# Start-up of the first feed-forward half: warm-up count, load order and queues, and the first group of gate/up products

A Trainium2 kernel in Tile, reviewed for correctness before it was run.

## The reference

~~~python
import math
import jax, jax.numpy as jnp
from jax import lax
import numpy as np
D_MODEL = 1024
BATCH = 1
SEQ = 512
DEPTH = 1
D_MIX = D_MODEL
HGRN_W = D_MIX // 2
CONV_W = D_MIX - HGRN_W
HGRN_HEADS = 4
HGRN_DV = HGRN_W // HGRN_HEADS
HGRN_DK = 128
HGRN_F = HGRN_HEADS * HGRN_DK
CONV_GROUPS = 8
CONV_K = 3
CHUNK = 64
MEM_LEN = 256
MEM_HEADS = 4
MEM_HD = D_MODEL // MEM_HEADS
D_FF = int(math.ceil(8 * D_MODEL / 3 / 256) * 256)
EPS = 1e-6
IN_COLS = 3 * HGRN_F // HGRN_F * 0 + HGRN_F + HGRN_F + HGRN_W + HGRN_W + 3 * CONV_W
kernel_name = "hybrid_hgrn2_shortconv_macaron_memxattn"
def rms_norm(x, g):
    xf = x.astype(jnp.float32)
    y = xf * lax.rsqrt(jnp.mean(xf * xf, axis=-1, keepdims=True) + EPS)
    return (y * g.astype(jnp.float32)).astype(x.dtype)
def swiglu(h, w_gate, w_up, w_down):
    return (jax.nn.silu(h @ w_gate) * (h @ w_up)) @ w_down
def hgrn2_chunkwise(q, k, v, logf):
    b_, s_, h_, dk = q.shape
    dv = v.shape[-1]
    n = s_ // CHUNK
    def to_chunks(t):
        return t.astype(jnp.float32).reshape(b_, n, CHUNK, h_, t.shape[-1]).transpose(1, 0, 3, 2, 4)
    qc, kc, vc, lc = to_chunks(q), to_chunks(k), to_chunks(v), to_chunks(logf)
    bc = jnp.cumsum(lc, axis=-2)
    causal = jnp.tril(jnp.ones((CHUNK, CHUNK), dtype=bool))[None, None, :, :, None]
    def step(state, inp):
        qi, ki, vi, bi = inp
        diff = bi[:, :, :, None, :] - bi[:, :, None, :, :]
        decay = jnp.exp(jnp.where(causal, diff, -jnp.inf))
        scores = jnp.einsum('bhtk,bhsk,bhtsk->bhts', qi, ki, decay)
        o = jnp.einsum('bhts,bhsv->bhtv', scores, vi) + \
            jnp.einsum('bhtk,bhkv->bhtv', qi * jnp.exp(bi), state)
        b_last = bi[:, :, -1:, :]
        new_state = jnp.exp(b_last[:, :, 0, :])[..., None] * state + \
            jnp.einsum('bhsk,bhsv->bhkv', ki * jnp.exp(b_last - bi), vi)
        return new_state, o
    s0 = jnp.zeros((b_, h_, dk, dv), jnp.float32)
    _, o = lax.scan(step, s0, (qc, kc, vc, bc))
    return o.transpose(1, 0, 3, 2, 4).reshape(b_, s_, h_, dv)
def causal_depthwise_conv(u, w):
    s_ = u.shape[1]
    up = jnp.pad(u, ((0, 0), (CONV_K - 1, 0), (0, 0)))
    return sum(w[:, j] * up[:, j:j + s_, :] for j in range(CONV_K))
def setup_inputs(seed: int = 0) -> dict:
    key = jax.random.key(seed)
    ks = jax.random.split(key, 24)
    L = DEPTH
    def w(k, shape, fan_in):
        return jax.random.normal(k, shape, jnp.float32) * fan_in ** -0.5
    def gain(k, shape):
        return 1.0 + 0.02 * jax.random.normal(k, shape, jnp.float32)
    return {
        "x": jax.random.normal(ks[0], (BATCH, SEQ, D_MODEL), jnp.float32),
        "mem": jax.random.normal(ks[1], (BATCH, MEM_LEN, D_MODEL), jnp.float32),
        "ffn1_norm": gain(ks[2], (L, D_MODEL)),
        "ffn1_gate": w(ks[3], (L, D_MODEL, D_FF), D_MODEL),
        "ffn1_up": w(ks[4], (L, D_MODEL, D_FF), D_MODEL),
        "ffn1_down": w(ks[5], (L, D_FF, D_MODEL), D_FF),
        "mix_norm": gain(ks[6], (L, D_MODEL)),
        "w_in": w(ks[7], (L, D_MODEL, IN_COLS), D_MODEL),
        "lb_param": 0.1 * jax.random.normal(ks[8], (L + 1, HGRN_F), jnp.float32),
        "hgrn_out_norm": gain(ks[9], (L, HGRN_W)),
        "conv_w": w(ks[10], (L, CONV_W, CONV_K), CONV_K),
        "w_out": w(ks[11], (L, D_MIX, D_MODEL), D_MIX),
        "xattn_norm": gain(ks[12], (L, D_MODEL)),
        "mem_norm": gain(ks[13], (L, D_MODEL)),
        "w_q_mem": w(ks[14], (L, D_MODEL, D_MODEL), D_MODEL),
        "w_kv_mem": w(ks[15], (L, D_MODEL, 2 * D_MODEL), D_MODEL),
        "w_o_mem": w(ks[16], (L, D_MODEL, D_MODEL), D_MODEL),
        "ffn2_norm": gain(ks[17], (L, D_MODEL)),
        "ffn2_gate": w(ks[18], (L, D_MODEL, D_FF), D_MODEL),
        "ffn2_up": w(ks[19], (L, D_MODEL, D_FF), D_MODEL),
        "ffn2_down": w(ks[20], (L, D_FF, D_MODEL), D_FF),
        "final_norm": gain(ks[21], (D_MODEL,)),
    }
def reference(x, mem, ffn1_norm, ffn1_gate, ffn1_up, ffn1_down, mix_norm, w_in,
              lb_param, hgrn_out_norm, conv_w, w_out, xattn_norm, mem_norm,
              w_q_mem, w_kv_mem, w_o_mem, ffn2_norm, ffn2_gate, ffn2_up,
              ffn2_down, final_norm):
    b_, s_, _ = x.shape
    lb_all = jnp.cumsum(jax.nn.softmax(lb_param.astype(jnp.float32), axis=0), axis=0)
    for l in range(DEPTH):
        x = x + 0.5 * swiglu(rms_norm(x, ffn1_norm[l]), ffn1_gate[l], ffn1_up[l], ffn1_down[l])
        h = rms_norm(x, mix_norm[l])
        z = h @ w_in[l]
        o1 = HGRN_F; o2 = o1 + HGRN_F; o3 = o2 + HGRN_W; o4 = o3 + HGRN_W
        o5 = o4 + CONV_W; o6 = o5 + CONV_W
        zq, zf, zi, zg = z[..., :o1], z[..., o1:o2], z[..., o2:o3], z[..., o3:o4]
        zb, zc, zu = z[..., o4:o5], z[..., o5:o6], z[..., o6:]
        lb = lb_all[l]
        f = lb + (1.0 - lb) * jax.nn.sigmoid(zf.astype(jnp.float32))
        logf = jnp.log(f)
        kk = 1.0 - f
        q = jax.nn.silu(zq.astype(jnp.float32)) * HGRN_DK ** -0.5
        shp_k = (b_, s_, HGRN_HEADS, HGRN_DK)
        o_h = hgrn2_chunkwise(q.reshape(shp_k), kk.reshape(shp_k),
                              zi.reshape(b_, s_, HGRN_HEADS, HGRN_DV), logf.reshape(shp_k))
        g_h = hgrn_out_norm[l].astype(jnp.float32).reshape(HGRN_HEADS, HGRN_DV)
        o_h = o_h * lax.rsqrt(jnp.mean(o_h * o_h, axis=-1, keepdims=True) + EPS) * g_h
        y_hgrn = (o_h.reshape(b_, s_, HGRN_W) * jax.nn.silu(zg.astype(jnp.float32))).astype(x.dtype)
        y_conv = zb * causal_depthwise_conv(zc * zu, conv_w[l])
        x = x + jnp.concatenate([y_hgrn, y_conv.astype(x.dtype)], axis=-1) @ w_out[l]
        hq = rms_norm(x, xattn_norm[l])
        mn = rms_norm(mem, mem_norm[l])
        qm = (hq @ w_q_mem[l]).reshape(b_, s_, MEM_HEADS, MEM_HD)
        kv = mn @ w_kv_mem[l]
        km = kv[..., :D_MODEL].reshape(b_, MEM_LEN, MEM_HEADS, MEM_HD)
        vm = kv[..., D_MODEL:].reshape(b_, MEM_LEN, MEM_HEADS, MEM_HD)
        sc = jnp.einsum('bshd,bmhd->bhsm', qm.astype(jnp.float32), km.astype(jnp.float32)) * MEM_HD ** -0.5
        p = jax.nn.softmax(sc, axis=-1)
        att = jnp.einsum('bhsm,bmhd->bshd', p, vm.astype(jnp.float32)).astype(x.dtype)
        x = x + att.reshape(b_, s_, D_MODEL) @ w_o_mem[l]
        x = x + 0.5 * swiglu(rms_norm(x, ffn2_norm[l]), ffn2_gate[l], ffn2_up[l], ffn2_down[l])
    return rms_norm(x, final_norm)
_drawn_inputs = setup_inputs
def setup_inputs(seed=0):
    import zlib
    import numpy as np
    out = dict(_drawn_inputs(seed))
    spreads = {}
    factors = {'ffn1_norm': 5.09,
     'lb_param': 8.0,
     'hgrn_out_norm': 8.0,
     'xattn_norm': 8.0,
     'mem_norm': 8.0,
     'ffn2_norm': 8.0,
     'final_norm': 2.744}
    for name, (base, spread) in spreads.items():
        noise = np.random.default_rng([zlib.crc32(name.encode()), seed]).standard_normal(out[name].shape)
        drawn = base * np.exp(spread * noise) if base else spread * noise
        out[name] = __import__('jax').numpy.asarray(drawn.astype(out[name].dtype))
    for name, factor in factors.items():
        out[name] = (out[name] * factor).astype(out[name].dtype)
    return out
~~~

## The kernel before

This version passed the check below.

Parts that the change does not touch are left out, as marked.

~~~python
import math
from contextlib import ExitStack
import concourse.bass as bass
import concourse.tile as tile
from concourse import mybir
from concourse._compat import with_exitstack
F32 = mybir.dt.float32
F32R = mybir.dt.float32r
U8 = mybir.dt.uint8
AF = mybir.ActivationFunctionType
ALU = mybir.AluOpType
AX = mybir.AxisListType
P = 128
D = 1024
S = 512
MEM = 256
FF = 2816
KT = D // P
FT = FF // P
NH = 4
TT = S // P
MT = MEM // P
MH = 4
EPS = 1e-6
QSCALE = 128 ** -0.5
SCSCALE = (D // MH) ** -0.5
LEVELS = [1, 2, 4, 8, 16, 32, 64]
V_FFN1, V_MIX, V_XATT, V_MEM, V_FFN2, V_FIN = 0, 8, 16, 24, 32, 40
V_HG, V_CONV, V_LB = 48, 52, 64
NV = 72
@with_exitstack
def decoder_layer(ctx: ExitStack, tc: tile.TileContext, xT, memT, vecs, masks, ident_d,
                  w1, w1d, w_in, w_i, w_out, w_q, w_k, w_v, w_o, w2, w2d, gfin, out):
    nc = tc.nc
    const = ctx.enter_context(tc.tile_pool(name="const", bufs=1))
    xpool = ctx.enter_context(tc.tile_pool(name="xpool", bufs=KT))
    wpool = ctx.enter_context(tc.tile_pool(name="wpool", bufs=3))
    tmp = ctx.enter_context(tc.tile_pool(name="tmp", bufs=2))
    sm = ctx.enter_context(tc.tile_pool(name="sm", bufs=2))
    psp = ctx.enter_context(tc.tile_pool(name="psp", bufs=8, space=bass.MemoryType.PSUM))
    def bank(name):
        return psp.tile([P, 512], F32, tag="ps", name=name)
    def r32(ap):
        return ap.bitcast(F32)
    inv_d = const.tile([P, 1], F32, name="inv_d")
    nc.vector.memset(inv_d, 1.0 / D)
    ones = const.tile([P, P], F32, name="ones")
    nc.vector.memset(ones, 1.0)
    mhalf = const.tile([P, 16], F32, name="mhalf")
    nc.vector.memset(mhalf, -0.5)
    ones_r = const.tile([P, P], F32R, name="ones_r")
    nc.vector.tensor_copy(ones_r, ones)
    early = const.tile([P, 1], F32, name="early")
    nc.scalar.activation(early, mhalf[:, :1], AF.Silu)
    warm = bank("warm")
    for i in range(13):
        nc.tensor.matmul(warm[:, :P], lhsT=ones, rhs=ones, start=True, stop=True)
    vec = const.tile([P, V_LB], F32, name="vec")
    nc.scalar.dma_start(vec, vecs[:, :V_LB])
    ident = const.tile([P, P], F32, name="ident")
    msk = const.tile([P, len(LEVELS), 2, 64], U8, name="msk")
    lbv_w = const.tile([P, 32], F32, name="lbv")
    lbv = lbv_w[:, :2 * NH].rearrange("p (r h) -> p r h", r=2)
    xall = xpool.tile([P, KT, S], F32, tag="x", name="xall", bufs=1)
    x = [xall[:, k] for k in range(KT)]
    n_unit = [0]
    def weights(src, shape):
        raw, hi, lo, load, split = weight_steps(src, shape)
        load(0, shape[0])
        split(0, shape[0])
        return hi, lo
    def weight_steps(src, shape):
        n = n_unit[0]
        n_unit[0] += 1
        raw = wpool.tile([P, 1024], F32, tag="raw", name=f"raw{n}")
        hi, lo = (wpool.tile([P, 1024], F32R, tag=t, name=f"{t}{n}") for t in ("whi", "wlo"))
        a, b = shape
        w = a * b
        def load(k0, k1, queue=nc.sync):
            c = slice(k0 * b, k1 * b)
            if len(src.shape) == 3:
                queue.dma_start(raw[:, c].rearrange("p (a b) -> p a b", a=src.shape[1]), src)
            else:
                queue.dma_start(raw[:, c], src[:, c])
        def split(k0, k1):
            c = slice(k0 * b, k1 * b)
            nc.scalar.activation(hi[:, c], raw[:, c], AF.Copy)
            nc.vector.tensor_tensor(lo[:, c], raw[:, c], r32(hi[:, c]), ALU.subtract)
        v = lambda t: t[:, :w].rearrange("p (a b) -> p a b", b=b)
        return raw, v(hi), v(lo), load, split
    def mm3(out, wh, wl, xh, xl, first, last):
        nc.tensor.matmul(out, lhsT=wh, rhs=xh, start=first, stop=False)
        nc.tensor.matmul(out, lhsT=wh, rhs=xl, start=False, stop=False)
        nc.tensor.matmul(out, lhsT=wl, rhs=xh, start=False, stop=last)
    def split_x(t, gcol, hi, lo):
        g = vec[:, gcol:gcol + 1]
        nc.scalar.activation(hi, t, AF.Copy, scale=g)
        nc.vector.scalar_tensor_tensor(lo, t, g, r32(hi), op0=ALU.mult, op1=ALU.subtract)
    class Norm:
        def __init__(self, name, n):
            self.name, self.n, self.acc = name, n, None
        def add(self, t):
            sq = tmp.tile([P, self.n], F32, tag="sq", name=f"sq_{self.name}")
            nc.scalar.activation(sq, t, AF.Square)
            if self.acc is None:
                self.acc = sm.tile([P, self.n], F32, tag=f"acc{self.n}", name=f"acc_{self.name}", bufs=1)
                nc.vector.tensor_copy(self.acc, sq)
            else:
                nc.vector.tensor_tensor(self.acc, self.acc, sq, ALU.add)
        def tokens(self):
            nt = self.n // P
            ps = bank(f"psn_{self.name}")
            for c in range(nt):
                nc.tensor.matmul(ps[:, c:c + 1], lhsT=self.acc[:, c * P:(c + 1) * P], rhs=inv_d,
                                 start=True, stop=True)
            rs = sm.tile([P, nt], F32, tag="rs", name=f"rs_{self.name}")
            nc.vector.tensor_scalar(rs, ps[:, :nt], EPS, None, op0=ALU.add)
            rst = sm.tile([P, nt], F32, tag="rst", name=f"rst_{self.name}")
            nc.gpsimd.tensor_tensor(rst, rs, mhalf[:, :nt], ALU.pow)
            hi = sm.tile([P, nt], F32R, tag="rsh", name=f"rsh_{self.name}")
            nc.vector.tensor_copy(hi, rst)
            lo = sm.tile([P, nt], F32, tag="rsl", name=f"rsl_{self.name}")
            nc.vector.tensor_tensor(lo, rst, r32(hi), ALU.subtract)
            self.dg = []
            for n, part in enumerate((r32(hi), lo)):
                dg = tmp.tile([P, nt, P], F32R, tag="t2", name=f"dg{n}_{self.name}")
                nc.vector.tensor_tensor(dg, ident.unsqueeze(1).broadcast_to([P, nt, P]),
                                        part.unsqueeze(2).broadcast_to([P, nt, P]), ALU.mult)
                self.dg.append(dg.rearrange("p c t -> p (c t)"))
            return rst
        def rows(self):
            ps = bank(f"psb_{self.name}")
            for n in range(2):
                nc.tensor.matmul(ps[:, :self.n], lhsT=ones_r, rhs=self.dg[n], start=n == 0, stop=n == 1)
            bc = sm.tile([P, self.n], F32, tag=f"rsb{self.n}", name=f"rsb_{self.name}", bufs=1)
            nc.scalar.activation(bc, ps[:, :self.n], AF.Copy)
            return bc
    def new_split(tag, pool, name, n=S, bufs=KT):
        return (pool.tile([P, n], F32R, tag=tag + "h", name=name + "h", bufs=bufs),
                pool.tile([P, n], F32R, tag=tag + "l", name=name + "l", bufs=bufs))
    def prepare(gcol, name):
        norm = Norm(name, S)
        out = []
        def tile_done(k):
            hi, lo = new_split("x", xpool, f"x_{name}{k}")
            split_x(x[k], gcol + k, hi, lo)
            norm.add(x[k])
            out.append((hi, lo))
        return norm, out, tile_done
    def residual(ps, k, scale):
        nc.vector.scalar_tensor_tensor(x[k], ps, scale, x[k], op0=ALU.mult, op1=ALU.add)
    CLASSIC = 4
    PARTS = ((0, 4), (4, 10), (10, 16), (16, FT))
    class Half:
        def __init__(self, name, hp, xs, norm, wgu, gcol):
            self.name, self.hp, self.xs, self.norm, self.wgu, self.gcol = name, hp, xs, norm, wgu, gcol
            self.hid = {}
        def hidden(self, m):
            n, i = m // 2, m % 2
            if n not in self.hid:
                self.hid[n] = tuple(self.hp.tile([P, 2, S], F32R, tag=t, name=f"{t}_{self.name}{n}", bufs=4)
                                    for t in ("ah", "al"))
            return tuple(t[:, i] for t in self.hid[n])
        def product(self, m, j):
            wh, wl = weights(self.wgu[m, j], (KT, P))
            p = bank(f"ps_{self.name}{m}_{j}")
            for k in range(KT):
                mm3(p, wh[:, k], wl[:, k], self.xs[k][0], self.xs[k][1], k == 0, k == KT - 1)
            return p
        def finish(self, m, ps):
            bc = self.bc
            t = tmp.tile([P, S], F32, tag="t0", name=f"t_{self.name}{m}")
            nc.vector.tensor_tensor(t, ps[0], bc, ALU.mult)
            nc.scalar.activation(t, t, AF.Silu)
            u = tmp.tile([P, S], F32, tag="t1", name=f"u_{self.name}{m}")
# ... lines 176 to 180 left out
        def quad(self, key, n, src):
            own = key in ("a11", "q1", "n2")
            pool, tag, bufs = (self.hp, "s" + key, 2) if own else (xpool, "x", KT)
            hi, lo = (pool.tile([P, 2, 256], F32R, tag=tag + t, name=f"{key}{t}_{self.name}{n}", bufs=bufs)
                      for t in "hl")
            nc.scalar.activation(hi, src, AF.Copy)
            nc.vector.tensor_tensor(lo, src, r32(hi), ALU.subtract)
            self.q.setdefault(key, []).append((hi, lo))
        def inputs_steps(self):
            name, hp = self.name, self.hp
            self.q, later = {}, []
            sub = lambda o, a, b: nc.vector.tensor_tensor(o, a, b, ALU.subtract)
# ... lines 193 to 195 left out
            raw = lambda key: hp.tile([P, 2, S], F32, tag="raw", name=f"{key}_{name}", bufs=6)
            self.tx = [hp.tile([P, 2, S], F32, tag=t, name=f"x{t}_{name}", bufs=4) for t in ("ah", "al")]
            tmps = [(raw(f"xa{n}"), raw(f"qn{n}")) for n in range(2)]
            self.tc = [raw(f"c{n}") for n in range(2)]
            steps = []
            for n in range(2):
                xb, comb = self.tx[n], self.tc[n]
# ... lines 203 to 214 left out
                def three(n=n, xb=xb, comb=comb, xa=xa, n2=n2):
                    sub(comb[:, :, :256], xa[:, :, :256], xa[:, :, 256:])
                    nc.vector.tensor_tensor(comb[:, :, 256:], xb[:, :, :256], n2, ALU.add)
                    self.quad("n2", n, n2)
                steps += [one, two, three]
            for key in ("a12", "d3", "a22", "q4"):
                for n in range(2):
                    t = (self.tx if key[0] == "a" else self.tc)[n]
                    h = t[:, :, :256] if key in ("a12", "d3") else t[:, :, 256:]
                    later.append(lambda key=key, n=n, h=h: self.quad(key, n, h))
            return steps, later
        def load(self, m):
            def tile(key):
                return self.hp.tile([P, 2, 512], F32, tag="raw", name=f"{key}_{self.name}{m}", bufs=6)
            def src(j, h):
                return self.wgu[m:m + 2, j, :, h * 512:(h + 1) * 512].rearrange("m p c -> p m c")
            b11, t1, b22, b21, t3 = (tile(k) for k in ("b11", "t1", "b22", "b21", "t3"))
            nc.sync.dma_start(b11, src(0, 0))
            nc.sync.dma_start(t1, src(0, 0))
            nc.gpsimd.dma_start(t1, src(1, 0), accum_op=ALU.add)
            nc.sync.dma_start(b22, src(1, 1))
            nc.sync.dma_start(b21, src(0, 1))
            nc.gpsimd.dma_start(t3, src(1, 0))
            nc.gpsimd.dma_start(t3, src(1, 1), accum_op=ALU.add)
            return dict(b11=b11, t1=t1, b22=b22, b21=b21, t3=t3)
        def unit(self, raw):
            n = n_unit[0]
            n_unit[0] += 1
            hi, lo = (wpool.tile([P, 2, 512], F32R, tag=t, name=f"{t}{n}") for t in ("whi", "wlo"))
            nc.scalar.activation(hi, raw, AF.Copy)
            nc.vector.tensor_tensor(lo, raw, r32(hi), ALU.subtract)
            return hi, lo
        def seven(self, m):
            name, hp = self.name, self.hp
            st = {}
            add = lambda o, a, b: nc.vector.tensor_tensor(o, a, b, ALU.add)
            sub = lambda o, a, b: nc.vector.tensor_tensor(o, a, b, ALU.subtract)
            def room(key):
                st[key] = bank(f"ps{key}_{name}{m}").rearrange("p (m t) -> p m t", m=2)
            def multiply(key, raw, quad, first):
                wh, wl = self.unit(raw)
                for i in range(2):
                    for k in range(4):
                        hi, lo = (t[:, k % 2] for t in self.q[quad][k // 2])
                        w = slice(k * P, (k + 1) * P)
                        o = st[key][:, i]
                        for n, (a, b) in enumerate(((wh, hi), (wh, lo), (wl, hi))):
                            nc.tensor.matmul(o, lhsT=a[:, i, w], rhs=b,
                                             start=first and i == 0 and k == 0 and n == 0,
                                             stop=k == 3 and n == 2, skip_group_check=True)
            def side(key):
                t = hp.tile([P, 2, 256], F32, tag=key, name=f"{key}_{name}{m}", bufs=1)
                nc.scalar.activation(t, st["A"], AF.Copy)
                st[key] = t
            def p1():
                st["raw"] = self.load(m)
                room("A")
                multiply("A", st["raw"]["b11"], "a11", True)
                side("s1")
            def p5():
                room("D")
                multiply("D", st["raw"]["t1"], "q1", True)
            def r6():
                raw = st["raw"]
                add(raw["t1"], raw["t1"], raw["b22"])
                multiply("A", raw["t1"], "n2", False)
                side("sV")
            def p2():
                room("B")
                multiply("B", st["raw"]["b21"], "a12", True)
                st["g"] = hp.tile([P, 2, S], F32, tag="g", name=f"g_{name}{m}", bufs=1)
                add(st["g"][:, :, :256], st["B"], st["s1"])
                nc.scalar.activation(st["g"][:, :, :256], st["g"][:, :, :256], AF.Silu)
            def r7():
                multiply("A", st["raw"]["t3"], "d3", False)
                side("s3")
                st["u"] = hp.tile([P, 2, S], F32, tag="u", name=f"u_{name}{m}", bufs=1)
                sub(st["u"][:, :, 256:], st["D"], st["s3"])
            def p4():
                raw = st["raw"]
                add(raw["b21"], raw["b21"], raw["t1"])
                multiply("A", raw["b21"], "a22", False)
                nc.scalar.activation(st["g"][:, :, 256:], st["A"], AF.Silu)
            def p3():
                multiply("D", st["raw"]["b22"], "q4", False)
                u = st["u"]
                sub(u[:, :, :256], st["D"], st["sV"])
                nc.vector.tensor_tensor(u, u, st["g"], ALU.mult)
                self.hidden(m)
                hi, lo = self.hid[m // 2]
                nc.scalar.activation(hi, u, AF.Copy)
                nc.vector.tensor_tensor(lo, u, r32(hi), ALU.subtract)
            return p1, p5, r6, p2, r7, p4, p3
        def run(self, first, begin, down, fill, last):
            p0, p1 = first() if first else ([self.product(0, 0), self.product(0, 1)], [self.product(1, 0)])
            p1.append(self.product(1, 1))
            self.norm.tokens()
            p2 = [self.product(2, 0)]
            self.bc = self.norm.rows()
            p2.append(self.product(2, 1))
            steps, later = self.inputs_steps()
            self.finish(0, p0)
            self.finish(1, p1)
            steps.pop(0)()
            p3 = [self.product(3, 0), self.product(3, 1)]
            self.finish(2, p2)
            steps.pop(0)()
            begin(steps + later, lambda: self.finish(3, p3))
            before = None
            for m in range(CLASSIC, FT, 2):
                p1, p5, r6, p2, r7, p4, p3 = self.seven(m)
                p1()
                if before:
                    for s in before:
                        s()
                p5()
                r6()
                part = [q for q, (a, b) in enumerate(PARTS) if b == m and m > CLASSIC]
                if part:
                    down(part[0])
# ... lines 335 to 340 left out
            last()
    def down_pairs(half, name, src, cut, steps, finish):
        k1 = PARTS[0][1]
        unit = lambda d: weights(src(d), src(d).shape[1:])
        units = [unit(0), unit(2)]
        finish()
        for d in range(0, KT, 2):
            wh, wl = units[d // 2]
            ps = [bank(f"psd_{name}0_{d + i}") for i in range(2)]
            for ks in (range(k1 - 1), range(k1 - 1, k1)):
                for i in range(2):
                    for k in ks:
                        hi, lo = half.hidden(k)
                        a, c = cut(i, k)
                        mm3(ps[i], wh[:, a, c], wl[:, a, c], hi, lo, k == 0, k == k1 - 1)
            if d < 4:
                units.append(unit(d + 4))
            for i in range(2):
                residual(ps[i], d + i, 0.5)
            for _ in range(3):
                if steps:
                    steps.pop(0)()
        for s in steps:
            s()
    def down_tile(half, name, d, part, src):
        k0, k1 = PARTS[part]
        wh, wl = weights(src(d, k0, k1), (k1 - k0, P))
        p = bank(f"psd_{name}{part}_{d}")
        for k in range(k0, k1):
            hi, lo = half.hidden(k)
            mm3(p, wh[:, k - k0], wl[:, k - k0], hi, lo, k == k0, k == k1 - 1)
        residual(p, d, 0.5)
    norm, xs, _ = prepare(V_FFN1, "f1")
    def first_tile():
        units = [weight_steps(w1[m, j], (KT, P)) for m, j in ((0, 0), (0, 1), (1, 0))]
        ps = [bank(f"ps_f1_{n}") for n in range(3)]
        queues = (nc.sync, nc.scalar, nc.gpsimd)
        def load(k0, k1):
            for u, queue in zip(units, queues):
                u[3](k0, k1, queue)
        nc.sync.dma_start(x[0], xT[:, 0])
        load(0, 1)
        nc.sync.dma_start(x[1], xT[:, 1])
        load(1, 3)
        nc.sync.dma_start(xall[:, 2:4], xT[:, 2:4])
        load(3, 8)
        nc.sync.dma_start(xall[:, 4:6], xT[:, 4:6])
        nc.sync.dma_start(xall[:, 6:8], xT[:, 6:8])
        cuts = [0, 1, 3, 8]
        for k0, k1 in zip(cuts, cuts[1:]):
            for k in range(k0, k1):
                hi, lo = new_split("x", xpool, f"x_f1{k}")
                split_x(x[k], V_FFN1 + k, hi, lo)
                xs.append((hi, lo))
                if k == k0:
                    for u in units:
                        u[4](k0, k1)
                for j in range(3):
                    mm3(ps[j], units[j][1][:, k], units[j][2][:, k], hi, lo, k == 0, k == KT - 1)
        for k in range(KT):
            norm.add(x[k])
        nc.scalar.dma_start(ident, ident_d)
        nc.scalar.dma_start(lbv, vecs[:, V_LB:V_LB + 8].rearrange("p (r h) -> p r h", r=2))
        for n in range(0, len(LEVELS), 4):
            e = min(n + 4, len(LEVELS))
            mskf = tmp.tile([P, 4, 2, 64], F32, tag="t2", name=f"mskf{n}")
            nc.scalar.dma_start(mskf[:, :e - n], masks[:, n:e])
            nc.vector.tensor_copy(msk[:, n:e], mskf[:, :e - n])
        return ps[:2], ps[2:]
    norm_m, xs_m, done_m = prepare(V_MIX, "mx")
    with tc.tile_pool(name="hid1", bufs=1, reuse_waits="tile") as hp:
        half = Half("f1", hp, xs, norm, w1, V_FFN1)
        def src1(d, k0, k1):
            return w1d[d, :, k0 * P:k1 * P]
        def begin1(steps, finish):
            down_pairs(half, "f1", lambda d: w1d[d:d + 2, :, :PARTS[0][1] * P].rearrange("d p c -> p d c"),
                       lambda i, k: (i, slice(k * P, (k + 1) * P)), steps, finish)
        def down1(part):
            for d in range(KT):
                down_tile(half, "f1", d, part, src1)
        L0, L1 = PARTS[-1]
        LATE = FT - 2
        psl = {}
        def early1(d):
            w = (LATE - L0) * P
            wh, wl = weights(w1d[d:d + 2, :, L0 * P:LATE * P].rearrange("d p c -> p d c"), (2, w))
            for i in range(2):
                p = psl[d + i] = bank(f"psd_f1l{d + i}")
                for k in range(L0, LATE):
                    hi, lo = half.hidden(k)
                    c = slice((k - L0) * P, (k - L0 + 1) * P)
                    mm3(p, wh[:, i, c], wl[:, i, c], hi, lo, k == L0, False)
        def fill1():
            early1(0)
        def last1():
            early1(2)
            wh, wl = weights(w1d[:4, :, LATE * P:].rearrange("d p c -> p d c"), (4, 2 * P))
            for d in range(4):
                for k in range(LATE, FT):
                    hi, lo = half.hidden(k)
                    c = slice((k - LATE) * P, (k - LATE + 1) * P)
                    mm3(psl[d], wh[:, d, c], wl[:, d, c], hi, lo, False, k == FT - 1)
                residual(psl[d], d, 0.5)
                done_m(d)
            for d in range(4, KT):
                down_tile(half, "f1", d, len(PARTS) - 1, src1)
                done_m(d)
        half.run(first_tile, begin1, down1, fill1, last1)
    norm_a, xs_a, done_a = prepare(V_XATT, "xa")
    with tc.tile_pool(name="mix", bufs=8, reuse_waits="tile") as mp:
        def big(name):
            return mp.tile([P, NH, S], F32, tag="b", name=name)
        def project(c):
            wh, wl = weights(w_in[c], (KT, P))
            p = bank(f"psz{c}")
            for k in range(KT):
                mm3(p, wh[:, k], wl[:, k], xs_m[k][0], xs_m[k][1], k == 0, k == KT - 1)
            return p
        mx = sm.tile([P, NH], F32, tag="lb0", name="lbmx")
        nc.vector.tensor_tensor(mx, lbv[:, 0], lbv[:, 1], ALU.max)
        le = sm.tile([P, 2, NH], F32, tag="lb1", name="lbe")
        nc.vector.tensor_tensor(le, lbv, mx.unsqueeze(1).broadcast_to([P, 2, NH]), ALU.subtract)
        nc.scalar.activation(le, le, AF.Exp)
        den = sm.tile([P, NH], F32, tag="lb2", name="lbden")
        nc.vector.tensor_tensor(den, le[:, 0], le[:, 1], ALU.add)
        nc.vector.reciprocal(den, den)
        lb = sm.tile([P, NH], F32, tag="lb3", name="lb")
        nc.vector.tensor_tensor(lb, le[:, 0], den, ALU.mult)
        omlb = sm.tile([P, NH], F32, tag="lb4", name="omlb")
        nc.vector.tensor_scalar(omlb, lb, -1.0, 1.0, op0=ALU.mult, op1=ALU.add)
        qkh = mp.tile([P, NH, S], F32R, tag="b", name="qkh")
        qkl = mp.tile([P, NH, S], F32R, tag="b", name="qkl")
# ... lines 473 to 478 left out
        bc = norm_m.rows()
        pf.append(project(7))
        for h in range(NH):
            p = pf[h]
            t = tmp.tile([P, S], F32, tag="t0", name=f"zf{h}")
# ... lines 484 to 487 left out
        for h in range(NH):
            p = project(h)
            t = tmp.tile([P, S], F32, tag="t0", name=f"zq{h}")
            nc.vector.tensor_tensor(t, p, bc, ALU.mult)
            nc.scalar.activation(t, t, AF.Silu)
            nc.vector.tensor_scalar(t, t, QSCALE, None, op0=ALU.mult)
            nc.vector.tensor_tensor(qa[:, h], t, f[:, h], ALU.mult)
            qk = tmp.tile([P, S], F32, tag="t1", name=f"qk{h}")
# ... lines 496 to 498 left out
        v = mp.tile([P, TT, 512], F32, tag="b", name="v")
        pv = [bank(f"psv{i}") for i in range(TT)]
        for k2 in range(KT // 2):
            wh, wl = weights(w_i[k2], (2, 512))
            for kk in range(2):
                k = 2 * k2 + kk
                for i in range(TT):
                    c = slice(i * P, (i + 1) * P)
                    a, b = xs_m[k]
                    nc.tensor.matmul(pv[i], lhsT=a[:, c], rhs=wh[:, kk], start=k == 0, stop=False)
# ... lines 509 to 512 left out
        sg = big("sg")
        ys = [None] * KT
        conv_state = {}
        def gate(h):
            p = project(12 + h)
            t = tmp.tile([P, S], F32, tag="t0", name=f"zg{h}")
            nc.vector.tensor_tensor(t, p, bc, ALU.mult)
            nc.scalar.activation(sg[:, h], t, AF.Silu)
        def conv_c(j):
            p = project(20 + j)
            t = tmp.tile([P, S], F32, tag="t0", name=f"zc{j}")
            nc.vector.tensor_tensor(t, p, bc, ALU.mult)
            conv_state[j] = t
        def conv_u(j):
            p = project(24 + j)
            u = tmp.tile([P, S], F32, tag="t1", name=f"zu{j}")
# ... lines 529 to 531 left out
            y = tmp.tile([P, S], F32, tag="t2", name=f"yc{j}")
            nc.vector.tensor_scalar(y, u, w(2), None, op0=ALU.mult)
            def tap(i, yy, uu):
                nc.vector.scalar_tensor_tensor(yy, uu, w(i), yy, op0=ALU.mult, op1=ALU.add)
# ... lines 536 to 544 left out
        def conv_b(j):
            p = project(16 + j)
            t = tmp.tile([P, S], F32, tag="t0", name=f"zb{j}")
# ... lines 548 to 560 left out
        kmix = mp.tile([P, 2, 2 * NH, P], F32, tag="b", name="kmix")
        tlf = mp.tile([P, NH * S], F32, tag="b", name="tl")
        sd = mp.tile([P, NH, TT, P], F32, tag="b", name="sd")
        for hh in range(NH):
            ps = bank(f"ps_s0_{hh}")
            for n, part in enumerate((qkh, qkl)):
                nc.tensor.matmul(ps, lhsT=ones_r, rhs=part[:, hh], start=n == 0, stop=n == 1)
# ... lines 568 to 576 left out
        for li, h in enumerate(LEVELS):
            nb = P // (2 * h)
            km = kmix[:, li % 2]
            for r in range(2):
                nc.scalar.activation(km.rearrange("p g (b u c) -> p g b u c", u=2, c=h)[:, :, :, r],
                                     kp[:, :, r].rearrange("p g (b u c) -> p g b u c", u=2, c=h)[:, :, :, r], AF.Copy)
            for half in range(2):
                ps = bank(f"ps_l{h}_{half}")
                for n in range(4):
                    g = 4 * half + n
                    qs = pick(qp[:, g], h, (P - h, 2), (2 * h, nb), (1, h))
                    nc.tensor.matmul(ps[:, n * P:(n + 1) * P], lhsT=km[:, g], rhs=qs, start=True, stop=True)
                pv = ps.rearrange("p (g r b c) -> p g r b c", g=4, r=2, c=h)
                for r in range(2):
                    nc.vector.copy_predicated(
                        sdp[:, 4 * half:4 * half + 4, r].rearrange("p g (b u c) -> p g b u c", u=2, c=h)[:, :, :, 1 - r],
                        msk[:, li, r].rearrange("p (b c) -> p b c", c=h).unsqueeze(1).broadcast_to([P, 4, nb, h]),
                        pv[:, :, r])
            nb2 = S // (2 * h)
            tv = tot.rearrange("p n (m r b u) -> p (n m) r b u", m=2, r=2, u=2)
            for r in range(2):
                qv = qp[:, :, r].rearrange("p g (b u c) -> p g b u c", u=2, c=h)[:, :, :, 1 - r]
                kv = kp[:, :, r].rearrange("p g (b u c) -> p g b u c", u=2, c=h)[:, :, :, r]
                shape = [P, 2 * NH, nb, h]
                nc.vector.tensor_tensor(qv, qv, tv[:, :, r, :, r].unsqueeze(3).broadcast_to(shape), ALU.mult)
                nc.vector.tensor_tensor(kv, kv, tv[:, :, r, :, 1 - r].unsqueeze(3).broadcast_to(shape), ALU.mult)
            nt = tlf[:, off:off + NH * nb2].rearrange("p (n b) -> p n b", n=NH)
            tu = tot.rearrange("p n (b u) -> p n b u", u=2)
            nc.vector.tensor_tensor(nt, tu[:, :, :, 0], tu[:, :, :, 1], ALU.mult)
            tot, off = nt, off + NH * nb2
            filler(2 if li < 4 else 1)
        so1 = mp.tile([P, NH, 2, P], F32, tag="b", name="so1")
        for half in range(2):
            ps = bank(f"ps_o1_{half}")
            for n in range(4):
                hh, i = 2 * half + n // 2, 2 * (n % 2)
                nc.tensor.matmul(ps[:, n * P:(n + 1) * P], lhsT=kb[:, hh, i * P:(i + 1) * P],
                                 rhs=qa[:, hh, (i + 1) * P:(i + 2) * P], start=True, stop=True)
            nc.scalar.activation(so1[:, 2 * half:2 * half + 2].rearrange("p n i t -> p (n i t)"), ps, AF.Copy)
        tv = tot.rearrange("p n (b u) -> p n b u", u=2)
        for hh in range(NH):
# ... lines 618 to 622 left out
        so2 = mp.tile([P, NH, 2, 256], F32, tag="b", name="so2")
        for hh in range(NH):
            ps = bank(f"ps_o2_{hh}")
            for i in range(2):
                nc.tensor.matmul(ps[:, i * 256:(i + 1) * 256], lhsT=kb[:, hh, i * P:(i + 1) * P],
# ... lines 628 to 636 left out
        ms = sm.tile([P, TT, NH], F32, tag="ms", name="ms")
        ob = mp.tile([P, TT, NH, P], F32, tag="b", name="o")
        on = [ob[:, i] for i in range(TT)]
        for i in range(TT):
            ps = bank(f"ps_o{i}")
            for hh in range(NH):
                for j in range(i + 1):
# ... lines 644 to 647 left out
            sq = tmp.tile([P, NH, P], F32, tag="sq", name=f"sqo{i}")
# ... lines 649 to 651 left out
        ro = sm.tile([P, TT, NH], F32, tag="ro", name="ro")
        nc.vector.tensor_scalar(ro, ms, 1.0 / P, EPS, op0=ALU.mult, op1=ALU.add)
        rp = sm.tile([P, TT * NH], F32, tag="rp", name="rp")
        nc.gpsimd.tensor_tensor(rp, ro.rearrange("p i n -> p (i n)"), mhalf, ALU.pow)
        for i in range(TT):
            nc.vector.tensor_tensor(on[i], on[i], rp[:, i * NH:(i + 1) * NH].unsqueeze(2).broadcast_to([P, NH, P]),
                                    ALU.mult)
        for hh in range(NH):
            ps = bank(f"ps_t{hh}")
            for i in range(TT):
                nc.tensor.transpose(ps[:, i * P:(i + 1) * P], on[i][:, hh], ident)
            t = tmp.tile([P, S], F32, tag="t0", name=f"yh{hh}")
# ... lines 664 to 670 left out
        kh = mp.tile([P, KT, MEM], F32R, tag="b", name="kh")
        kl = mp.tile([P, KT, MEM], F32R, tag="b", name="kl")
        memh = mp.tile([P, KT, MEM], F32R, tag="b", name="memh")
        meml = mp.tile([P, KT, MEM], F32R, tag="b", name="meml")
        vh = mp.tile([P, MT, D], F32R, tag="b", name="vh")
        vl = mp.tile([P, MT, D], F32R, tag="b", name="vl")
        def memory(k):
            t = tmp.tile([P, 2, MEM], F32, tag="t2", name=f"mem{k}")
            nc.sync.dma_start(t, memT[:, k:k + 2])
            for n in range(2):
                split_x(t[:, n], V_MEM + k + n, memh[:, k + n], meml[:, k + n])
                norm_k.add(t[:, n])
        order = [4, 5, 6, 7, 0, 1, 2, 3]
        for m in range(KT):
            wh, wl = weights(w_out[m], (KT, P))
            p = bank(f"psw{m}")
            for n, k in enumerate(order):
                mm3(p, wh[:, k], wl[:, k], ys[k][0], ys[k][1], n == 0, n == KT - 1)
# ... lines 689 to 696 left out
        for m in range(KT):
            wh, wl = weights(w_k[m], (KT, P))
            p = bank(f"psk{m}")
            for k in range(KT):
                mm3(p[:, :MEM], wh[:, k], wl[:, k], memh[:, k], meml[:, k], k == 0, k == KT - 1)
            t = tmp.tile([P, MEM], F32, tag="t0", name=f"km{m}")
# ... lines 703 to 707 left out
            if m == 3:
                bc = norm_a.rows()
        qs = [None] * KT
        at = [None] * KT
        def queries(m):
            wh, wl = weights(w_q[m], (KT, P))
            p = bank(f"psq{m}")
            for k in range(KT):
                mm3(p, wh[:, k], wl[:, k], xs_a[k][0], xs_a[k][1], k == 0, k == KT - 1)
            t = tmp.tile([P, S], F32, tag="t0", name=f"qm{m}")
# ... lines 718 to 723 left out
        def scores(h):
            if h % 2 == 0:
                prob["pair"] = mp.tile([P, 2, TT, MEM], F32, tag="b", name=f"pr{h}")
            pr = prob["pair"][:, h % 2]
            for i2 in range(2):
                ps = bank(f"pssc{h}_{i2}")
                for ii in range(2):
                    c = slice((2 * i2 + ii) * P, (2 * i2 + ii + 1) * P)
                    for n in range(2):
                        m = 2 * h + n
# ... lines 734 to 738 left out
                mxs = sm.tile([P, 2], F32, tag="mxs", name=f"mxs{h}_{i2}")
                nc.vector.tensor_reduce(mxs, ps.rearrange("p (i m) -> p i m", i=2), AX.X, ALU.max)
                nmx = sm.tile([P, 2], F32, tag="nmx", name=f"nmx{h}_{i2}")
                nc.vector.tensor_scalar(nmx, mxs, -SCSCALE, None, op0=ALU.mult)
                den = sm.tile([P, 2], F32, tag="den", name=f"den{h}_{i2}")
                for ii in range(2):
                    nc.scalar.activation(pr[:, 2 * i2 + ii], ps[:, ii * MEM:(ii + 1) * MEM], AF.Exp,
                                         bias=nmx[:, ii:ii + 1], scale=SCSCALE, accum_out=den[:, ii:ii + 1])
                rec = sm.tile([P, 2], F32, tag="rec", name=f"rec{h}_{i2}")
                nc.vector.reciprocal(rec, den)
                for ii in range(2):
                    nc.vector.tensor_scalar(pr[:, 2 * i2 + ii], pr[:, 2 * i2 + ii], rec[:, ii:ii + 1], None,
                                            op0=ALU.mult)
            prob[h] = pr
        def memory_values():
            pv = [bank(f"psvm{i}") for i in range(4)]
            for k in range(KT):
                wh, wl = weights(w_v[k], (2, 512))
                a, b = memh[:, k], meml[:, k]
                for i in range(MT):
                    c = slice(i * P, (i + 1) * P)
                    for j in range(2):
                        p = pv[2 * i + j]
# ... lines 762 to 772 left out
        def turn(h):
            pr = prob[h]
            pt = mp.tile([P, MT, 2, S], F32R, tag="b", name=f"pt{h}")
# ... lines 776 to 821 left out
    with tc.tile_pool(name="hid2", bufs=1, reuse_waits="tile") as hp:
        half = Half("f2", hp, xs_2, norm_2, w2, V_FFN2)
        L0 = PARTS[-1][0]
        def src2(d, k0, k1):
            return w2d[k0:k1, :, d * P:(d + 1) * P].rearrange("k p c -> p k c")
        def begin2(steps, finish):
            down_pairs(half, "f2", lambda d: w2d[:PARTS[0][1], :, d * P:(d + 2) * P].rearrange("k p c -> p k c"),
                       lambda i, k: (k, slice(i * P, (i + 1) * P)), steps, finish)
# ... lines 830 to 839 left out
        gf = [xpool.tile([P, 512], F32, tag="xh", name=f"gf{j}", bufs=KT) for j in range(2)]
# ... lines 841 to 843 left out
        LASTK = 3
# ... lines 845 to 857 left out
        def finish_tile(i):
            y = [xpool.tile([P, 512], F32, tag="xl", name=f"y{i}_{j}", bufs=KT) for j in range(2)]
            ss = sm.tile([P, 2], F32, tag="ss", name=f"ss{i}")
            for j in range(2):
# ... lines 862 to 866 left out
                sq = tmp.tile([P, 512], F32, tag="sq", name=f"sqy{i}_{j}")
                nc.scalar.activation(sq, y[j], AF.Square, scale=D ** -0.5, accum_out=ss[:, j:j + 1])
            rs = sm.tile([P, 1], F32, tag="rsf", name=f"rsf{i}")
            nc.vector.scalar_tensor_tensor(rs, ss[:, :1], EPS, ss[:, 1:], op0=ALU.add, op1=ALU.add)
            rst = sm.tile([P, 24], F32, tag="rstf", name=f"rstf{i}")[:, :1]
            nc.gpsimd.tensor_tensor(rst, rs, mhalf[:, :1], ALU.pow)
            return y, rst
        def store_tile(i, y, rst):
            a, b = (1, 0) if i < TT - 1 else (0, 1)
            yg = tmp.tile([P, 512], F32, tag="t2", name=f"yg{i}")
            nc.gpsimd.tensor_tensor(yg, y[a], gf[a], ALU.mult)
            o = tmp.tile([P, 512], F32, tag="t0", name=f"oa{i}")
            nc.scalar.activation(o, yg, AF.Copy, scale=rst)
            nc.sync.dma_start(out[i * P:(i + 1) * P, a * 512:(a + 1) * 512], o)
            o = tmp.tile([P, 512], F32, tag="t1", name=f"ob{i}")
# ... lines 882 to 888 left out
_ORDER = ["xT", "memT", "vecs", "masks", "ident_d", "w1", "w1d", "w_in", "w_i", "w_out", "w_q", "w_k",
# ... lines 890 to 933 left out
def kernel(**inputs):
# ... lines 935 to 940 left out
    for name in _ORDER:
        a = laid[name]
        arrays[f"in_{name}"] = a
        args.append(nc.dram_tensor(f"in_{name}", a.shape, mybir.dt.from_np(a.dtype), kind="ExternalInput").ap())
    args.append(nc.dram_tensor("out", (S, D), F32, kind="ExternalOutput").ap())
# ... lines 946 to 952 left out
~~~

## The change

The start of the kernel is bound by loads, so the first pass over the x tiles should feed as many products as possible. The change makes that pass compute all four products of hidden tiles 0 and 1, instead of three followed by a separate fourth. The fourth weight unit borrows slots of the hidden pool that are idle at that time, because the weight pool has only three. The x and weight loads are cut into finer steps spread over the sync, scalar and gpsimd queues, and the tensor engine's warm-up is shortened to suit.

~~~diff
--- before.py
+++ after.py
@@ -52,9 +52,9 @@
     nc.vector.tensor_copy(ones_r, ones)
     early = const.tile([P, 1], F32, name="early")
     nc.scalar.activation(early, mhalf[:, :1], AF.Silu)
     warm = bank("warm")
-    for i in range(13):
+    for i in range(10):
         nc.tensor.matmul(warm[:, :P], lhsT=ones, rhs=ones, start=True, stop=True)
     vec = const.tile([P, V_LB], F32, name="vec")
     nc.scalar.dma_start(vec, vecs[:, :V_LB])
     ident = const.tile([P, P], F32, name="ident")
@@ -68,13 +68,13 @@
         raw, hi, lo, load, split = weight_steps(src, shape)
         load(0, shape[0])
         split(0, shape[0])
         return hi, lo
-    def weight_steps(src, shape):
+    def weight_steps(src, shape, tiles=None):
         n = n_unit[0]
         n_unit[0] += 1
-        raw = wpool.tile([P, 1024], F32, tag="raw", name=f"raw{n}")
-        hi, lo = (wpool.tile([P, 1024], F32R, tag=t, name=f"{t}{n}") for t in ("whi", "wlo"))
+        raw, hi, lo = tiles or (wpool.tile([P, 1024], F32R if t[0] == "w" else F32, tag=t, name=f"{t}{n}")
+                                for t in ("raw", "whi", "wlo"))
         a, b = shape
         w = a * b
         def load(k0, k1, queue=nc.sync):
             c = slice(k0 * b, k1 * b)
@@ -305,10 +305,9 @@
                 nc.scalar.activation(hi, u, AF.Copy)
                 nc.vector.tensor_tensor(lo, u, r32(hi), ALU.subtract)
             return p1, p5, r6, p2, r7, p4, p3
         def run(self, first, begin, down, fill, last):
-            p0, p1 = first() if first else ([self.product(0, 0), self.product(0, 1)], [self.product(1, 0)])
-            p1.append(self.product(1, 1))
+            p0, p1 = first() if first else ([self.product(m, j) for j in range(2)] for m in range(2))
             self.norm.tokens()
             p2 = [self.product(2, 0)]
             self.bc = self.norm.rows()
             p2.append(self.product(2, 1))
@@ -371,32 +370,30 @@
             mm3(p, wh[:, k - k0], wl[:, k - k0], hi, lo, k == k0, k == k1 - 1)
         residual(p, d, 0.5)
     norm, xs, _ = prepare(V_FFN1, "f1")
     def first_tile():
-        units = [weight_steps(w1[m, j], (KT, P)) for m, j in ((0, 0), (0, 1), (1, 0))]
-        ps = [bank(f"ps_f1_{n}") for n in range(3)]
-        queues = (nc.sync, nc.scalar, nc.gpsimd)
-        def load(k0, k1):
-            for u, queue in zip(units, queues):
+        spare = (half.hp.tile([P, 1024], F32, tag="raw", name="raw_f1x", bufs=6),
+                 half.hp.tile([P, 1024], F32R, tag="ah", name="whi_f1x", bufs=4),
+                 half.hp.tile([P, 1024], F32R, tag="al", name="wlo_f1x", bufs=4))
+        units = [weight_steps(w1[n // 2, n % 2], (KT, P), spare if n == 3 else None) for n in range(4)]
+        ps = [bank(f"ps_f1_{n}") for n in range(4)]
+        cuts = [0, 1, 2, 4, 6, 8]
+        steps = list(zip(cuts, cuts[1:]))
+        for k0, k1 in steps:
+            other = nc.scalar if k1 <= 4 else nc.sync
+            for queue, t in ((nc.sync, slice(0, 256)), (other, slice(256, 512))):
+                queue.dma_start(xall[:, k0:k1, t], xT[:, k0:k1, t])
+            for u, queue in zip(units, (nc.sync, other, nc.gpsimd, nc.gpsimd)):
                 u[3](k0, k1, queue)
-        nc.sync.dma_start(x[0], xT[:, 0])
-        load(0, 1)
-        nc.sync.dma_start(x[1], xT[:, 1])
-        load(1, 3)
-        nc.sync.dma_start(xall[:, 2:4], xT[:, 2:4])
-        load(3, 8)
-        nc.sync.dma_start(xall[:, 4:6], xT[:, 4:6])
-        nc.sync.dma_start(xall[:, 6:8], xT[:, 6:8])
-        cuts = [0, 1, 3, 8]
-        for k0, k1 in zip(cuts, cuts[1:]):
+        for k0, k1 in steps:
             for k in range(k0, k1):
                 hi, lo = new_split("x", xpool, f"x_f1{k}")
                 split_x(x[k], V_FFN1 + k, hi, lo)
                 xs.append((hi, lo))
                 if k == k0:
                     for u in units:
                         u[4](k0, k1)
-                for j in range(3):
+                for j in range(4):
                     mm3(ps[j], units[j][1][:, k], units[j][2][:, k], hi, lo, k == 0, k == KT - 1)
         for k in range(KT):
             norm.add(x[k])
         nc.scalar.dma_start(ident, ident_d)
~~~

## The check

The check is the build for the chip, then a run in the instruction-level simulator with its race detector on. The run must end, and the outputs must be finite and agree with the reference within bounds. The ways it can end:

A. it passes
B. a data race: two accesses to the same memory (SBUF, PSUM or DRAM) that nothing orders, a PSUM bank conflict among them
C. a semaphore race: a wait that different increments can meet, or an increment or clear that is not ordered with a wait and can change what the wait sees
D. deadlock or hang: instructions wait on each other for ever, whether the build finds the cycle, the simulator stops, or the run times out
E. NaN or inf turns up in an output or on the way
F. wrong values: finite, but they differ from the reference by more than the check allows
G. a read of memory that was never written or still holds another tile's data, or an access out of bounds
H. the build refuses the kernel: no space, an operand or instruction that the hardware rules do not allow, or a check of the builder such as low-precision accumulation
I. the chip stops the program with an error

## The review, before the run

**Borrowed slots (least trusted place).** `spare` takes one slot each of `half.hp` tags "raw" (6), "ah" (4) and "al" (4).
- Sizes: [P, 1024] at 4 bytes is 4 KiB, the same as the existing [P, 2, 512] tiles. The `bufs` values agree with the other calls, so the pool does not grow.
- "raw": the six input tiles (xa, qn, c for n = 0, 1) follow the spare, so the seventh tile waits for it. The spare's only readers are the ACT and DVE halves of `split`, the last one for columns k = 6..7. Those depend only on gpsimd loads and come earlier in the code. The later b11, t1 and so on still wait for the same input tiles as before.
- "ah"/"al": spare, hid0, hid1 and one tx tile make four. hid2 then reuses a free slot. The spare's last readers are the k = 7 matmuls on `ps[3]`, long before `p3` of `seven(4)`. hid3 onward waits for the same tiles as before. No cycle appears under either rotating or free-pool assignment.
- Sharing F32 and F32R in these tags is not new, since `self.tx` is F32 in "ah"/"al". The spare's hi and lo are F32R and written as F32R by `split`, as the matmul operands need.

**Weight pool.** Units 0 to 2 take the three slots of "raw", "whi" and "wlo". Unit 3 takes none because `tiles or (...)` never evaluates the generator. In the generator, `t[0] == "w"` gives F32R to whi/wlo and F32 to raw, as before. `product(2, 0)` next takes a slot that frees once its first-tile unit's matmuls end.

**PSUM.** The bank order is warm, four products, psn, p2, psb, p2. Formerly it was warm, three, one from `product(1, 1)`, then the same, so pressure on the eight slots is unchanged. Each of the four accumulations owns a bank, starts at `k == 0` and stops at `k == KT - 1`. Interleaving across banks clears no other group's bits.

**Load coverage.** `cuts = [0, 1, 2, 4, 6, 8]` covers k = 0..7 once. The slices 0:256 and 256:512 cover all 512 tokens, so every byte of `xall` is written once. `u[3](k0, k1, queue)` writes columns k0·128 to k1·128, and `u[4](k0, k1)` splits exactly those at `k == k0`. Both loops use the same `steps`, so no unloaded column is read. `xT[:, k0:k1, t]` has shape [128, n, 256] on both sides.

**Ordering.** `split_x(x[k])` and `norm.add(x[k])` now depend on two DMAs, possibly from two queues. Both write the tile `xall` and overlap `x[k]`, so Tile derives both waits. The two halves are disjoint. There are 10 software-queue loads and 20 hardware-queue loads here, so the DMA lanes are reused, as the 11 sync and scalar loads of the old start-up already did. The start-up loads go to first-use destinations, so a scalar load cannot wait on compute that waits for it.

**Python.** `half` is a closure variable of `decoder_layer`, already bound to the "f1" object when `half.run(first_tile, ...)` calls the function. The later `for half in range(2)` rebinding comes after. `ps[:2], ps[2:]` now gives two pairs, so removing `p1.append` fits. The fallback generator unpacks into two lists in the order (0,0), (0,1), (1,0), (1,1), the same as before. `finish(1, p1)` therefore finds both banks. The second half's call is not shown, but the fallback exists for it.

**Numerics.** Each product keeps the order hi·hi, hi·lo, lo·hi over ascending k, so the sums for product (1,1) are the same. The `warm` bank is not read in any code shown, so ten matmuls instead of thirteen change no value.

**Other operand rules.** The gpsimd loads are F32 to F32, with no cast. The smallest run is 512 bytes. No engine gains a PSUM access it lacked.

What remains is the slot reuse in a pool opened with `reuse_waits="tile"`. An input tile now reuses a slot there, where formerly all six were first occupants. The shown first writes of c1 are on the vector engine, and the same mechanism already serves the later raw tiles.

A 0.93, B 0.015, C 0.005, D 0.02, E 0.003, F 0.007, G 0.005, H 0.013, I 0.002

Forecast: A

## The result

The version passed the check. It also gave the right result on a Trainium2 chip.

## Which parts matter

Each of these was run through the same check:

- the change without its part at lines 56 to 56 (from `for i in range(13):`) of the kernel before: passed the check
- the change without its part at lines 375 to 390 (from `units = [weight_steps(w1[m, j], (KT, P)) for m, j in ((0, 0), (0, 1), `) of the kernel before: was refused by the build ("IndexError: list index out of range /   line 946, in kernel: decoder_layer(tc, *args) /   line 447, in decoder_layer: half.run(first_tile, begin1, down1, fill1, last1)")

## Why

The change holds because each borrowed or shared resource has its last old use before its first new use in code order, and because the counts agree.

**Borrowed slots.** `spare` takes one slot in each of "raw" (6), "ah" (4) and "al" (4).
- The spare raw tile is last read by `u[4](k0, k1)` at the final step, k0 = 6.
- The spare hi and lo tiles are last read by the `mm3(ps[j], ...)` matmuls at k = 7, j = 3.
- All of that precedes `self.inputs_steps()`. Its six "raw" tiles and the spare make seven claims on six slots, so one waits for work that is already behind it.
- In "ah" and in "al", the spare, two hidden tiles and one `self.tx` tile fill the four slots. The next hidden tile is first written in `p3` of `seven(4)`, when the spare is long finished.

**What a slip here would do.** Suppose unit 3 had come from `wpool` with its three slots. The waiter is unit 3's step-0 load and split, early in the code. The holders are units 0 to 2, whose raw tiles are last read by their splits at k0 = 6 and whose hi and lo tiles by their matmuls at k = 7, all later in the code. Unit 3 would then wait for one of them to finish, so at best the fourth product would run late. Whether the scheduler would find an order or the build would stop was not run.

**Counts.** Four units, four banks, `for j in range(4)` and the removed `p1.append` belong together.
- The run without lines 375 to 390 keeps `range(4)` with three banks, so at k = 0 the fourth pass indexes `ps[3]`.
- That fits the printed "IndexError: list index out of range" under `half.run(first_tile, ...)`. The innermost frame is not printed.

**Load coverage.** Both loops walk the same `steps`, cut from `cuts = [0, 1, 2, 4, 6, 8]`, and the slices 0:256 and 256:512 fill all 512 tokens. Had the list ended at 6, `xs` would hold six pairs, so `product(2, 0)` would index past its end at `self.xs[6]` while the kernel is built. Besides, `norm.add(x[6])` would name bytes that no load writes, and no group would reach `k == KT - 1`. This was not run.

**Two queues into one tile.** `x[k]` is now filled by two DMAs, on different queues in the early steps. They write disjoint halves, and Tile derives the waits of `split_x` and `norm.add` from the overlap. The passing race check agrees.

**PSUM and numerics.** The bank sequence is unchanged: warm, four products, then psn, p2, psb, p2. Each group has its own bank. Product (1, 1) keeps the same order of terms over ascending k.

**Warm-up.** The run with thirteen matmuls also passed, so the step from thirteen to ten does not matter to this check.

**Not settled.** No run isolates the spare tiles, the queue assignment or the finer cuts. No timing is shown, so whether the start-up became faster is open. The behaviour of `reuse_waits="tile"` rests only on the passing runs.

## On a chip

The version also gave the right result on a Trainium2 chip, so values are not left open for that run. Speed is: the Trainium skill's page "TensorE: Matmul & The Clock Gate" says the array starts at half clock and warms with activity, and nothing shown measures whether ten warm-up matmuls and the new queue split help.

## The review in hindsight

The forecast was right. The step that decided it was following each spare tile to its last reader: "Those depend only on gpsimd loads and come earlier in the code", and for hi and lo "the k = 7 matmuls on `ps[3]`, long before `p3` of `seven(4)`". With the slot counts, that closed the deadlock suspicion at the place it trusted least.

It also matched the four banks with the removed append. The run without lines 375 to 390 confirms that the units and banks must match `range(4)`; it stops before the caller unpacks the banks, so no run tests the append.

One small gap: DMA-lane reuse was closed by the precedent of "the 11 sync and scalar loads of the old start-up". That does not cover the software lanes. The old start-up had only 3 gpsimd loads and the new one has 10, against 8 software lanes. A better precedent stood in `load(self, m)`: 3 gpsimd DMAs on each of 9 trips, 27 in the first half alone, in the kernel that had already passed.

## What to carry to other kernels

When a tile is borrowed from another pool's tag, list the claims on that tag in code order against its `bufs`, and check that the borrowed tile's last reader stands before the first claim that needs its slot. When a group of parallel products grows by one, check every count that must agree: units, banks, the inner loop's range and what the caller unpacks. Here, three units and three banks under a loop of four were enough for the build to refuse the kernel. When loads are cut finer, drive the load loop and the use loop from the same list, as `steps` does here.
